# A change to a kernel

A Trainium2 kernel in raw Bass for eight cores. Each change is traced through the code before it is run; then its result is given, and at the end why.

## The inputs

From the reference program:

~~~python
D_MODEL = 1024
BATCH = 8
SEQ = 2048
DEPTH = 1
MEM_LEN = 256
EPS = 1e-6
RET_HEADS = 4
RET_DK = 128
RET_DV = 256
CHUNK = 128
ROPE_BASE = 10000.0
Q_W = RET_HEADS * RET_DK
V_W = RET_HEADS * RET_DV
LRU_WIDTH = 1024
LRU_BLOCKS = 8
LRU_BLOCK = LRU_WIDTH // LRU_BLOCKS
CONV_W = 4
LRU_C = 8.0
IN_W = 2 * Q_W + 2 * V_W + 2 * LRU_WIDTH
N_BRANCH = 2
D_FF = 2816
X_HEADS = 4
X_HD = D_MODEL // X_HEADS
kernel_name = "hybrid_retention_rglru_macaron_xattn"
def setup_inputs(seed: int = 0) -> dict:
    key = jax.random.key(seed)
    ks = iter(jax.random.split(key, 64))
    def nrm(shape, scale):
        return jax.random.normal(next(ks), shape, jnp.float32) * scale
    def gain(shape):
        return 1.0 + nrm(shape, 0.02)
    L, D = DEPTH, D_MODEL
    lam_a = jax.random.uniform(next(ks), (L, LRU_WIDTH), jnp.float32, 0.9, 0.999)
    return {
        "x": nrm((BATCH, SEQ, D), 1.0),
        "mem": nrm((BATCH, MEM_LEN, D), 1.0),
        "ffn1_norm": gain((L, D)),
        "ffn1_w1": nrm((L, D, D_FF), D ** -0.5),
        "ffn1_w3": nrm((L, D, D_FF), D ** -0.5),
        "ffn1_w2": nrm((L, D_FF, D), D_FF ** -0.5),
        "mix_norm": gain((L, D)),
        "w_in": nrm((L, D, IN_W), D ** -0.5),
        "ret_gn": gain((L, V_W)),
        "w_ret_o": nrm((L, V_W, D), V_W ** -0.5),
        "conv_w": nrm((L, CONV_W, LRU_WIDTH), CONV_W ** -0.5),
        "conv_b": nrm((L, LRU_WIDTH), 0.01),
        "w_rgate": nrm((L, LRU_BLOCKS, LRU_BLOCK, LRU_BLOCK), LRU_BLOCK ** -0.5),
        "b_rgate": nrm((L, LRU_WIDTH), 0.01),
        "w_igate": nrm((L, LRU_BLOCKS, LRU_BLOCK, LRU_BLOCK), LRU_BLOCK ** -0.5),
        "b_igate": nrm((L, LRU_WIDTH), 0.01),
        "lru_lambda": jnp.log(lam_a) - jnp.log1p(-lam_a),
        "w_lru_o": nrm((L, LRU_WIDTH, D), LRU_WIDTH ** -0.5),
        "w_branch_gate": nrm((L, D, N_BRANCH * D), D ** -0.5),
        "b_branch_gate": nrm((L, N_BRANCH * D), 0.01),
        "w_out": nrm((L, D, D), D ** -0.5),
        "xattn_norm": gain((L, D)),
        "mem_norm": gain((L, D)),
        "w_xq": nrm((L, D, D), D ** -0.5),
        "w_xk": nrm((L, D, D), D ** -0.5),
        "w_xv": nrm((L, D, D), D ** -0.5),
        "w_xo": nrm((L, D, D), D ** -0.5),
        "ffn2_norm": gain((L, D)),
        "ffn2_w1": nrm((L, D, D_FF), D ** -0.5),
        "ffn2_w3": nrm((L, D, D_FF), D ** -0.5),
        "ffn2_w2": nrm((L, D_FF, D), D_FF ** -0.5),
        "final_norm": gain((D,)),
    }
~~~

## The kernel

This version passes the check below. Parts that the changes do not touch are left out, as marked.

~~~python
import math
import heapq
import contextlib
import numpy as np
import concourse.bass as bass
import concourse.mybir as mybir
from concourse.bass_utils import run_bass_kernel_spmd
F32 = mybir.dt.float32
BF16 = mybir.dt.bfloat16
F16 = mybir.dt.float16
I32 = mybir.dt.int32
AF = mybir.ActivationFunctionType
# ... lines 13 to 31 left out
class H:
    __slots__ = ("name", "lw", "lr", "vb")
    def __init__(self, name="", vb=None):
        self.name = name
        self.vb = vb
        self.lw = None
        self.lr = []
class Op:
    __slots__ = ("eng", "fn", "id", "deps", "cost", "tab", "dma", "succ", "nd", "ready", "fin", "st", "touch",
                 "pos", "marked", "idx", "sem", "semval", "prev", "clock", "key", "tie")
class Banks:
    def __init__(self, prog, keep=1, cap=8):
        self.prog, self.keep, self.cap = prog, keep, cap
        self.tiles = []
    def next(self):
        v = len(self.prog.tiles)
        self.prog.tiles.append(self)
        self.tiles.append(v)
        self.prog.hb.append(H("bank", v))
        return v
class BankAPs:
    def __init__(self, nc, prog):
        self.t = [nc.alloc_psum_tensor("bank%d" % i, [128, 512], F32) for i in range(8)]
# ... lines 55 to 57 left out
class Prog:
    def __init__(self, plan=None):
        self.ops = []
# ... lines 61 to 63 left out
        self.bankmap = plan["bank"] if plan else None
        self.first = set()
        self.tie = None
    def add(self, eng, fn, reads=(), writes=(), cost=0.0, tab=None, dma=0):
        op = Op()
        op.eng, op.fn, op.id, op.cost, op.tab, op.dma = eng, fn, len(self.ops), cost, tab, dma
        deps = {}
        touch = set()
        for h in reads:
            if h.lw is not None:
                deps[h.lw.id] = h.lw
            if h.vb is not None:
                touch.add(h.vb)
                for r in h.lr:
                    if r.eng != eng:
                        deps[r.id] = r
        for h in writes:
            if h.lw is not None:
                deps[h.lw.id] = h.lw
            for r in h.lr:
                deps[r.id] = r
            if h.vb is not None:
                touch.add(h.vb)
# ... lines 87 to 91 left out
        op.deps = list(deps.values())
        op.touch = touch
        op.tie = self.tie
        self.ops.append(op)
        return op
    def schedule(self, plan=None):
        ops = self.ops
        for op in ops:
# ... lines 100 to 102 left out
        for op in ops:
# ... lines 104 to 106 left out
        for op in reversed(ops):
            m = 0.0
            for x in op.succ:
                v = bl[x.id] + lat(op, x.eng)
                if v > m:
                    m = v
            bl[op.id] = m + op.cost + (DMA_LAT if op.dma else 0.0)
            op.key = -bl[op.id]
        for op in ops:
            if op.tie is not None:
                op.key = min(op.key, op.tie.key)
# ... lines 118 to 124 stand in the diff
                if op.dma:
                    op.key = ls[op.id] - (2e9 if op.id in self.first else 1e9)
        nt = len(self.tiles)
        left = [0] * nt
        first = [None] * nt
        for op in ops:
            for v in op.touch:
                left[v] += 1
                if first[v] is None:
# ... lines 134 to 136 left out
        for v in range(nt):
            if first[v] is not None:
                assert first[v].id not in acq
                acq[first[v].id] = v
# ... lines 141 to 153 left out
        def can_take(op):
            v = acq[op.id]
# ... lines 156 to 164 left out
            b = min(free, key=lambda x: (freeat[x], x))
# ... lines 166 to 182 left out
        for op in ops:
# ... lines 184 to 186 left out
        def candidate(e):
            t = tfree[e]
            best = None
            for op in avail[e]:
# ... lines 191 to 198 left out
                elif e == "pe" and op.id in acq:
# ... lines 200 to 204 left out
                k = (st, op.key, op.id)
# ... lines 206 to 208 left out
        n = len(ops)
        stale = set(ENGS)
        while n:
# ... lines 212 to 227 left out
            if op.id in acq:
                v = acq[op.id]
# ... lines 230 to 236 left out
                if prevtile[b] is not None:
                    h = self.hb[prevtile[b]]
                    extra.setdefault(op.id, []).extend(x.id for x in ([h.lw] + h.lr))
# ... lines 240 to 247 left out
            if op.dma:
# ... lines 249 to 252 left out
                if gate is not None:
                    extra.setdefault(op.id, []).append(gate.id)
                w.append(op)
                s2 = max(end, ringfree[e])
                need = op.dma * DMA_NS_PER_B
                end = s2 + need
                for q in DMAQ:
                    if q != e:
                        other = min(need, max(0.0, ringfree[q] - s2))
# ... lines 262 to 288 left out
        self.span = max(op.fin for op in ops)
        self.order = order
        return {"order": {e: [o.id for o in order[e]] for e in ENGS}, "bank": phys, "extra": extra,
                "time": [(o.st, o.fin) for o in ops]}
    def latest(self, plan):
        ops = self.ops
# ... lines 295 to 298 left out
        later = [[] for _ in ops]
        for i, ds in plan["extra"].items():
            if not ops[i].dma:
                for d in ds:
                    later[d].append(i)
        ls = [0.0] * len(ops)
        st = plan["time"]
        span = max(f for _, f in st)
        for op in sorted(ops, key=lambda o: (-st[o.id][0], -o.id)):
            dur = op.cost + op.dma * DMA_NS_PER_B + (DMA_LAT if op.dma else 0.0)
            m = span - dur
            for x in op.succ:
                v = ls[x.id] - lat(op, x.eng) - dur
                if v < m:
                    m = v
            for i in later[op.id]:
                v = ls[i] - lat(op, ops[i].eng) - dur
                if v < m:
                    m = v
            if op.id in nxt:
                v = ls[nxt[op.id]] - op.cost
                if v < m:
                    m = v
            ls[op.id] = m
        return ls
    def apply(self, plan):
        ops = self.ops
        assert len(ops) == len(plan["time"])
        self.order = {e: [ops[i] for i in plan["order"][e]] for e in ENGS}
        for e in ENGS:
            for i, op in enumerate(self.order[e]):
                op.pos = i
        for op, (st, fin) in zip(ops, plan["time"]):
            op.st, op.fin = st, fin
        for i, ds in plan["extra"].items():
            have = {d.id for d in ops[i].deps}
            for d in ds:
                if d not in have:
                    ops[i].deps.append(ops[d])
    def emit(self, nc):
        self.apply(self.plan)
        order = self.order
        for op in self.ops:
# ... lines 342 to 354 left out
        total = len(self.ops)
        n = 0
        while n < total:
            moved = False
            for e in ENGS:
                while ptr[e] < len(order[e]):
                    op = order[e][ptr[e]]
                    if any(d.id not in done for d in op.deps):
# ... lines 363 to 365 left out
                    deps = list(op.deps)
                    if op.dma and op.prev is not None:
                        deps.append(op.prev)
                    deps.sort(key=lambda d: -d.fin)
# ... lines 370 to 388 left out
                    waits[op.id] = wl
# ... lines 390 to 395 left out
                    done.add(op.id)
# ... lines 397 to 407 left out
        with contextlib.ExitStack() as st:
# ... lines 409 to 411 left out
            def run(ename, eng):
                waited = {}
                for op in order[ename]:
                    ws = {}
                    for d in waits[op.id]:
# ... lines 417 to 420 left out
                        if waited.get(id(s), 0) >= v:
                            continue
                        waited[id(s)] = v
                        ws[id(s)] = (s, v)
# ... lines 425 to 439 left out
class View:
    __slots__ = ("ap", "hs")
    def __init__(self, ap, hs):
        self.ap = ap
        self.hs = list(hs)
def esize(dt):
    return 2 if dt in (BF16, F16) else 4
# ... lines 447 to 456 left out
    def buf(self, name, off, dt, n):
        es = esize(dt)
        off = int(round(off))
        assert off % 32 == 0 and off + n * es <= self.kb * 1024, (name, off, n)
        t = self.nc.alloc_sbuf_tensor_at(name, [128, n], dt, offset=self.base + off)
        return Buf(self, t, off, dt, n)
class Buf:
    def __init__(self, ar, t, off, dt, n):
        self.ar, self.t, self.off, self.dt, self.n = ar, t, off, dt, n
    def v(self, start=0, *shape):
        if not shape:
            shape = (self.n - start,)
        n = int(np.prod(shape))
        assert start + n <= self.n
        ap = self.t[:, start:start + n]
        if len(shape) == 2:
            ap = ap.rearrange("p (a b) -> p a b", a=shape[0])
        elif len(shape) == 3:
            ap = ap.rearrange("p (a b c) -> p a b c", a=shape[0], b=shape[1])
        es = esize(self.dt)
        b0 = self.off + start * es
        b1 = b0 + n * es
        return View(ap, self.ar.h[b0 // GRAN:(b1 - 1) // GRAN + 1])
T = 2048
D = 1024
KC = 8
TB = 512
NTB = 4
NM = 22
EPS = 1e-6
MEM = 256
# ... lines 488 to 493 left out
KB = 1024
# ... lines 495 to 511 left out
GKEEP = 1
RWU = 5
TR1 = 14
TR2 = 8
TR3 = 16
PASSES = 3
VERB = 0
GEV = [0, 1, 0, 1]
GCAP = 2
EARLY = 2
GSCHED = [0, 0, 0, 1, 1, 2, 2, 1, 1, 1, 1, 1, 1, 1, 1, 0]
MSCHED = [2, 4, 4, 4, 4] + [0] * 11
KT_DVE = True
# ... lines 525 to 531 stand in the diff
ORDER0 = "x0 r x1 w0 x2 x3 w1 x4 w2 x5 x6 x7 w3 x8 x9 w4 x10 x11 x12 x13 x14 x15"
WIN0 = 3
WAVE = 4
CHUNKS = [4] + [2] * 9
def act_cost(n, nap=0):
    return 120 + 0.9 * n + 93 * nap
def dve_cost(n, f=1.08):
    return 130 + f * n
def pool_cost(n, f=2.13):
    return 170 + f * n
# ... lines 542 to 544 left out
def build(stage=None):
    if stage is None:
        stage = STAGE
    _, P = record(stage, None)
    plan = P.schedule()
    best = P.span, plan
    for _ in range(PASSES):
# ... lines 552 to 556 left out
    P.span, plan = best
    build.prog = P
    nc, P = record(stage, plan)
    P.emit(nc)
    return nc
def record(stage, plan):
    nc = bass.Bass("TRN2", target_bir_lowering=False)
    P = Prog(plan)
    def dram(name, shape, kind="ExternalInput", dt=F32):
        return nc.dram_tensor(name, list(shape), dt, kind=kind).ap()
    x_d = dram("x", [T, D])
    mem_d = dram("mem", [MEM, D])
    w13_d = [dram("f%d_w13" % i, [NM, 128, 2 * KC * 128]) for i in (1, 2)]
    w2_d = [dram("f%d_w2" % i, [NM, 128, D]) for i in (1, 2)]
# ... lines 571 to 584 left out
    park_d = nc.dram_tensor("park", [T, D], F32).ap()
# ... lines 586 to 588 left out
    gate_d = nc.dram_tensor("gate_scr", [KC, 128, 2 * T], F16).ap()
# ... lines 590 to 592 left out
    h_park = [H("park%d" % i) for i in range(16)]
# ... lines 594 to 612 left out
    A = Arena(nc, ARENA_KB)
    banks = BankAPs(nc, P)
    hbk = P.hb
    X = A.buf("X", 0, F32, 16 * D)
    X2 = A.buf("X2", 96 * KB, F32, 8 * D)
    hTb = A.buf("hT", 64 * KB, BF16, NTB * KC * TB)
    hTh = A.buf("hTh", 64 * KB, F16, NTB * KC * TB)
    HID = [A.buf("HID%d" % i, o * KB, BF16, 4 * NM * 128) for i, o in enumerate((0, 22, 96, 118))]
    WS = [A.buf("WS%d" % i, (140 + 7 * i) * KB, F16, 28 * 128) for i in range(NSLOT)]
    WSB = [A.buf("WSB%d" % i, (140 + 7 * i) * KB, BF16, 2 * D) for i in range(NSLOT)]
    W2 = A.buf("W2", 154 * KB, BF16, NM * D)
# ... lines 624 to 629 stand in the diff
            self.hb = [A.buf("%sHB%d" % (name, i), o * KB, dt, D) for i, o in enumerate(offs)]
            self.junk = A.buf(name + "JK", junk * KB, BF16, D)
            self.hc = [A.buf("%sHC%d" % (name, i), o * KB, F16, D) for i, o in enumerate(offs)]
            self.dt = dt
            self.to = to or dt
            self.n = 0
            self.rowbuf = A.buf(name + "ROW", row * KB, F32, D)
    N1 = Norm("n1", (128, 130, 132, 134), 44, BF16, 60, F16)
    NX = Norm("nx", (56, 58), 199, BF16, 60)
    NQ = Norm("nq", (165, 167, 169, 171), 173, BF16, 112)
# ... lines 640 to 652 stand in the diff
    XW = A.buf("XW", 108 * KB, BF16, 2 * D)
    def xt(tt):
        return X.v(tt * D, D)
    def xh(tt, half):
        return X.v(tt * D + half * 512, 512)
    def hT(tb, k):
        return hTb.v((tb * KC + k) * TB, TB)
    def hT_tb(tb, b=None):
        return (b or hTb).v(tb * KC * TB, KC, TB)
    def hhs(tb, half=None):
        if half is None:
            return hTb.v(tb * KC * TB, KC * TB).hs
        return [hTb.v((tb * KC + k) * TB + half * 256, 256).hs[0] for k in range(KC)]
    def mm_group(out_ap, bank, pairs, extra_reads=(), cols=512, start=True, stop=True, skip=False, writes=()):
        def fn(e):
            ins = None
            n = len(pairs)
            for i, (l, r) in enumerate(pairs):
                ins = e.matmul(out_ap, l, r, start=(start and i == 0), stop=(stop and i == n - 1), skip_group_check=skip)
            return ins
        P.add("pe", fn, reads=extra_reads, writes=[hbk[bank]] + list(writes), cost=len(pairs) * mm_cost(cols))
# ... lines 674 to 687 left out
    def dve(fn, reads, writes, n, f=1.08):
        P.add("dve", fn, reads=reads, writes=writes, cost=dve_cost(n, f))
    def pool(fn, reads, writes, cost):
        P.add("pool", fn, reads=reads, writes=writes, cost=cost)
    def sp_dma(out, in_, reads, writes, nbytes):
        P.add("sp", lambda e: e.dma_start(out=out, in_=in_), reads=reads, writes=writes, cost=400, dma=nbytes)
# ... lines 694 to 704 left out
    def load_x(tt, after=()):
        v = x0(tt)
        sp_dma(v.ap, x_d[tt * 128:(tt + 1) * 128, :], list(after), v.hs, 128 * D * 4)
    ROWIDX = {"ffn1_norm": 0, "mix_norm": 1, "xattn_norm": 2, "ffn2_norm": 3, "final_norm": 4, "mem_norm": 5}
    def load_row(name, nb, after=()):
        v = nb.rowbuf.v()
        r = ROWIDX[name]
        sp_dma(v.ap, bass.AP(rows_d.tensor, r * D, [[0, 128], [1, D]]), list(after), v.hs, 128 * D * 4)
# ... lines 713 to 723 left out
    def tiny(out, in0, s1, s2, op0, op1=None):
        dve(lambda e: e.tensor_scalar(out, in0, s1, s2, op0) if op1 is None else e.tensor_scalar(out, in0, s1, s2, op0, op1),
            cst.hs, cst.hs, 1)
    def consts_late(gate):
# ... lines 728 to 733 left out
        sp_dma(pc.ap, prm_d, gate, pc.hs, 128 * NPCOL * 4)
# ... lines 735 to 764 left out
        act(cc(17), cc(16), AF.Exp, cst.hs, cst.hs, 1, tab=S_EXP)
        act(cc(18), cc(17), AF.Ln, cst.hs, cst.hs, 1, tab=S_LN, bias=cc(1), scale=-1.0)
# ... lines 767 to 774 left out
        dve(lambda e: e.tensor_tensor(io_g.ap, io_g.ap, io_h.ap, ALU.subtract), io_g.hs + io_h.hs, io_g.hs, 256)
        dve(lambda e: e.tensor_tensor(io_g.ap, io_g.ap, io_h.ap, ALU.subtract), io_g.hs + io_h.hs, io_g.hs, 256)
        dve(lambda e: e.scalar_tensor_tensor(epsr.ap, io_g.ap, cc(19), io_h.ap, ALU.mult, ALU.add),
            io_g.hs + io_h.hs + cst.hs, epsr.hs, 256)
        for h in range(4):
            lo = cc(1) if h == 0 else cc(10 + h)
            dve(lambda e, lo=lo, h=h: e.tensor_tensor(cc(20 + h), lo, cc(11 + h), ALU.subtract), cst.hs, cst.hs, 1)
            dve(lambda e, h=h: e.tensor_scalar(sel.ap[:, h * 128:(h + 1) * 128], onesb.ap, cc(20 + h), None, ALU.mult),
                onesb.hs + cst.hs, sel.hs, 128)
    def centre_v(h):
        w = WVS.v(0, KC, 256)
        m = WVM.v()
        o = WVB.v(0, KC, 256)
        sp_dma(WVS.v().ap, wv_d[h], [], w.hs, 128 * KC * 256 * 4)
        dve(lambda e: e.tensor_reduce(m.ap, w.ap, mybir.AxisListType.X, ALU.add), w.hs, m.hs, KC * 256)
        dve(lambda e: e.tensor_scalar(m.ap, m.ap, 1.0 / 256.0, None, ALU.mult), m.hs, m.hs, 8)
        mb = bass.AP(m.ap.tensor, m.ap.offset, [list(m.ap.ap[0]), [1, KC], [0, 256]])
        dve(lambda e: e.tensor_tensor(o.ap, w.ap, mb, ALU.subtract), w.hs + m.hs, o.hs, KC * 256)
# ... lines 793 to 799 stand in the diff
                dve(lambda e: e.tensor_scalar(c.ap, a.ap, math.pi, -TWO_PI, ALU.is_gt, ALU.mult), a.hs, c.hs, TB, 0.6)
            else:
                dve(lambda e: e.tensor_scalar(c.ap, a.ap, -math.pi, TWO_PI, ALU.is_lt, ALU.mult), a.hs, c.hs, TB, 0.6)
            dve(lambda e: e.tensor_tensor(a.ap, c.ap, a.ap, ALU.add), a.hs + c.hs, a.hs, TB)
        def clamp():
            dve(lambda e: e.tensor_scalar(a.ap, a.ap, PI_LO, -PI_LO, ALU.min, ALU.max), a.hs, a.hs, TB, 0.6)
        pool(lambda e: e.iota(bi.ap, [[1, TB]], base=tb * TB, channel_multiplier=0), [], b.hs, 1000)
        dve(lambda e: e.tensor_copy(a.ap, bi.ap), b.hs, a.hs, TB, 0.6)
        dve(lambda e: e.tensor_scalar(a.ap, a.ap, cc(4), None, ALU.mult), a.hs + cst.hs, a.hs, TB, 0.6)
        dve(lambda e: e.tensor_scalar(bi.ap, a.ap, 1.0 / TWO_PI, None, ALU.mult), a.hs, b.hs, TB, 0.6)
# ... lines 810 to 815 left out
        act(b.ap, a.ap, AF.Sin, a.hs, b.hs, TB, tab=S_SIN)
        dve(lambda e: e.tensor_scalar(b.ap, b.ap, cc(5), None, ALU.mult), b.hs + cst.hs, b.hs, TB, 0.6)
        sp_dma(rope_d[1][:, tb * TB:(tb + 1) * TB], b.ap, b.hs, [h_rope[1][tb]], 128 * TB * 4)
# ... lines 819 to 821 left out
        act(c.ap, a.ap, AF.Sin, a.hs, c.hs, TB, tab=S_SIN)
        sp_dma(rope_d[0][:, tb * TB:(tb + 1) * TB], c.ap, c.hs, [h_rope[0][tb]], 128 * TB * 4)
# ... lines 824 to 826 left out
        hs = [h_stat[j]]
# ... lines 828 to 832 left out
    def norm_T(nb, src, row, j, dst_ap, dst_hs, bk):
# ... lines 834 to 837 left out
        dve(lambda e: e.scalar_tensor_tensor(hb.ap, src.ap, r, row.ap, ALU.mult, ALU.mult),
            src.hs + rh + row.hs, hb.hs, D)
        if bk is None:
# ... lines 841 to 847 left out
        b = bk.next()
# ... lines 849 to 861 left out
    def norm_x(nb, src, tt, row, bk):
        tb, j = divmod(tt, 4)
        d = hT_tb(tb, hTh if nb.to is F16 else hTb)
        norm_T(nb, src, row, tt, d.ap[:, :, j * 128:(j + 1) * 128], hhs(tb, j // 2), bk)
    out_ops = []
    def final_tile(src, tt, row):
        r, rh = rstd_of(NE, src.ap, src.hs, tt)
        o = OST.v((tt % 2) * D, D)
        dve(lambda e: e.scalar_tensor_tensor(o.ap, src.ap, r, row.ap, ALU.mult, ALU.mult),
            src.hs + rh + row.hs, o.hs, D)
        sp_dma(out_d[tt * 128:(tt + 1) * 128, :], o.ap, o.hs, [h_out], 128 * D * 4)
        out_ops.append(P.ops[-1])
    MORDER = [0, 1, 2] + list(range(11, 16)) + list(range(3, 11)) + list(range(16, 22))
    class FFN:
# ... lines 876 to 880 left out
        def load13(self, after=((), ())):
# ... lines 882 to 886 left out
            for r in range(2):
                v = raw.v(r * D, D)
                wdma(v.ap, w13_d[self.which][m][:, r * D:(r + 1) * D], list(after[r]), v.hs, 128 * D * 4)
# ... lines 890 to 892 left out
            b12, b22, b11, b21 = (s.v(i * 512, 512) for i in (2, 3, 0, 1))
            t2, t3, t4 = (s.v(i * 512, 512) for i in (4, 5, 6))
            self.pend = [(t3, b22, b12), (b12, b12, b11), (t2, b22, b12), (t4, b21, t2)]
# ... lines 896 to 899 left out
        def wsum(self, m, pend=None):
            for d, x, y in pend or self.pend:
                f = (lambda e, d=d, x=x, y=y: e.tensor_tensor(d.ap, x.ap, y.ap, ALU.subtract))
# ... lines 903 to 906 left out
        def load2(self, m):
            v = W2.v(m * D, D)
            wdma(v.ap, w2_d[self.which][m], [], v.hs, 128 * D * 4)
        def sums(self, p):
            a, b = 2 * p, 2 * p + 1
            q = [hTh.v((t * KC + 4 * k) * TB, 4 * TB) for t in (a, b) for k in range(2)]
            s1, s2, s4 = (SUM[p].v(i * 4 * TB, 4 * TB) for i in range(3))
            for d, x, y, op in ((s1, q[2], q[3], ALU.add), (q[2], q[0], q[2], ALU.subtract), (s2, s1, q[0], ALU.subtract),
                                (s4, q[1], s2, ALU.subtract)):
                dve(lambda e, d=d, x=x, y=y, op=op: e.tensor_tensor(d.ap, x.ap, y.ap, op), x.hs + y.hs, d.hs, 4 * TB, 0.55)
        def unit(self, m, p, bk):
            a, b = 2 * p, 2 * p + 1
            s = WS[m % NSLOT]
            def mov(i):
                if i < 0:
                    return [SUM[p].v((-1 - i) * 4 * TB + k * TB, TB) for k in range(4)]
                t, h = divmod(i, 2)
                return [hTh.v(((a + t) * KC + 4 * h + k) * TB, TB) for k in range(4)]
            def prod(bank, w, i, start):
                wv = s.v(w * 512, 4, 128)
                mv = mov(i)
                hs = list(wv.hs)
                for x in mv:
                    hs += x.hs
                mm_group(banks[bank][:, :], bank, [(wv.ap[:, k, :], mv[k].ap) for k in range(4)], hs, start=start, skip=True)
# ... lines 932 to 934 left out
            al, be, ep = bk.next(), bk.next(), bk.next()
            def cp(e):
                act(e.ap, banks[al][:, :], AF.Copy, [hbk[al]], e.hs, TB)
            def addb(e, bank):
                dve(lambda g: g.tensor_tensor(e.ap, banks[bank][:, :], e.ap, ALU.add), [hbk[bank]] + e.hs, e.hs, TB)
            def hid(t):
                f = HID[t].v(0, 4, NM * 128).ap[:, :, m * 128:(m + 1) * 128]
                hs = []
                for j in range(4):
                    hs += HID[t].v(j * NM * 128 + m * 128, 128).hs
                return f, hs
            prod(al, 0, 0, True)
            cp(e1)
            prod(be, 1, 1, True)
            addb(e1, be)
            act(e1.ap, e1.ap, AF.Silu, e1.hs, e1.hs, TB, tab=S_SILU)
            prod(al, 4, -2, False)
            cp(e2)
            prod(ep, 5, 2, True)
            prod(al, 2, -1, False)
            cp(e4)
            addb(e4, ep)
            prod(al, 3, -3, False)
            ha, hha = hid(a)
            bv = banks[al][:, :].rearrange("p (j c) -> p j c", j=4)
            e1v = e1.ap.rearrange("p (j c) -> p j c", j=4)
            dve(lambda g: g.tensor_tensor(ha, bv, e1v, ALU.mult), [hbk[al]] + e1.hs, hha, TB)
            prod(ep, 6, 3, False)
            addb(e2, ep)
            act(e2.ap, e2.ap, AF.Silu, e2.hs, e2.hs, TB, tab=S_SILU)
            hb_, hhb = hid(b)
# ... lines 966 to 968 left out
        def plain(self, m, t, bk):
            s = WS[m % NSLOT]
            u = self.units
            self.units += 1
            e1 = EV[(u % 3) * 3].v()
            b1, b3 = bk.next(), bk.next()
            for r, b in ((0, b1), (1, b3)):
                wv = s.v(r * D, KC, 128)
                for hf in range(2):
                    c = slice(hf * 256, (hf + 1) * 256)
                    mm_group(banks[b][:, c], b, [(wv.ap[:, k, :], hTh.v((t * KC + k) * TB, TB).ap[:, c]) for k in range(KC)],
                             wv.hs + hhs(t, hf), cols=256)
            act(e1.ap, banks[b1][:, :], AF.Silu, [hbk[b1]], e1.hs, TB, tab=S_SILU)
            f = HID[t].v(0, 4, NM * 128).ap[:, :, m * 128:(m + 1) * 128]
            hs = []
            for j in range(4):
                hs += HID[t].v(j * NM * 128 + m * 128, 128).hs
            bv = banks[b3][:, :].rearrange("p (j c) -> p j c", j=4)
            ev = e1.ap.rearrange("p (j c) -> p j c", j=4)
            dve(lambda g: g.tensor_tensor(f, bv, ev, ALU.mult), [hbk[b3]] + e1.hs, hs, TB)
        def up(self, side=()):
            bk = Banks(P, 2)
            side = list(side)
            npl = NPLAIN if self.which == 0 else 0
            for t in range(2):
                for m in range(npl):
                    self.plain(m, t, bk)
            self.sums(0)
            done = [0, 0]
            def go(p):
# ... lines 999 to 1001 left out
                if p or m >= npl:
                    self.unit(m, p, bk)
                done[p] += 1
                if p == 1 and self.n13 < NM:
# ... lines 1006 to 1011 left out
            while done[1] < NM:
                go(1)
                if done[0] < NM:
                    go(0)
            for m in MORDER:
                self.load2(m)
        def down(self, src_d, hsrc, post, side=()):
            bk = Banks(P, 2)
            side = list(side)
            def xload(tt):
                v = XR.v((tt % 3) * D, D)
                sp_dma(v.ap, src_d[tt * 128:(tt + 1) * 128, :], [hsrc[tt]] if hsrc else [], v.hs, 128 * D * 4)
                return v
            def mms(tt, half, b, ms, start, stop):
                tb, j = divmod(tt, 4)
                pairs, hs = [], []
                for m in ms:
                    hd = HID[tb].v(j * NM * 128 + m * 128, 128)
                    w = W2.v(m * D + half * 512, 512)
                    pairs.append((hd.ap, w.ap))
                    hs += hd.hs + w.hs
                mm_group(banks[b][:, :], b, pairs, hs, start=start, stop=stop, skip=True)
            def fin(tt, bs):
                v = xload(tt)
                for half in range(2):
                    xv = XR.v((tt % 3) * D + half * 512, 512)
                    dve(lambda e, b=bs[half], xv=xv: e.scalar_tensor_tensor(xv.ap, banks[b][:, :], 0.5, xv.ap, ALU.mult, ALU.add),
                        [hbk[bs[half]]] + xv.hs, xv.hs, 512)
                post(tt, v)
            bs = [[bk.next(), bk.next()] for _ in range(WAVE)]
            i = 0
            for n in CHUNKS:
                for tt in range(WAVE):
                    for half in range(2):
                        mms(tt, half, bs[tt][half], MORDER[i:i + n], i == 0, i + n == NM)
                i += n
            for tt in range(WAVE):
                fin(tt, bs[tt])
            for tt in range(WAVE, 16):
                bt = [bk.next(), bk.next()]
                for half in range(2):
                    mms(tt, half, bt[half], MORDER, True, True)
                fin(tt, bt)
                if side:
# ... lines 1056 to 1061 stand in the diff
        row = [None]
        mt_all = MT.v(0, KC, MEM)
        def jn(mt):
            def f():
                if mt == 0:
                    row[0] = load_row("mem_norm", NM_, gate)
                s = MST.v(0, D)
                sp_dma(s.ap, mem_d[mt * 128:(mt + 1) * 128, :], gate, s.hs, 128 * D * 4)
                norm_T(NM_, s, row[0], mt, mt_all.ap[:, :, mt * 128:(mt + 1) * 128], mt_all.hs, bk_side)
# ... lines 1071 to 1073 left out
        def jproj(src_d, dst, fp):
            def f():
                b = bk_side.next()
                for j in range(2):
                    fc = 2 * fp + j
                    w = XW.v(j * D, KC, 128)
                    wdma(XW.v(j * D, D).ap, src_d[fc], gate, w.hs, 128 * D * 4)
                    mm_group(banks[b][:, j * 256:(j + 1) * 256], b,
# ... lines 1082 to 1089 left out
        def jM(h):
            def f():
# ... lines 1092 to 1097 left out
                for kp in range(4):
                    b = bk_side.next()
                    for j in range(2):
                        kt = 2 * kp + j
                        xk = [XKT.v((2 * h + e_) * MEM, MEM) for e_ in range(2)]
                        mm_group(banks[b][:, j * 256:(j + 1) * 256], b,
# ... lines 1104 to 1107 left out
                sp_dma(m_dr[:, h * KC * MEM:(h + 1) * KC * MEM], MT.v().ap, MT.v().hs, [h_md[h]], 128 * KC * MEM * 2)
            return f
        def jV(h):
            def f():
# ... lines 1112 to 1116 left out
                for mc in range(2):
                    for half in range(2):
                        b = bk_side.next()
                        xv = [XVT.v((2 * h + e_) * MEM + mc * 128, 128) for e_ in range(2)]
                        mm_group(banks[b][:, :], b,
                                 [(xv[e_].ap, ws[e_].ap[:, half * 512:(half + 1) * 512]) for e_ in range(2)],
                                 ws[0].hs + ws[1].hs + xv[0].hs + xv[1].hs)
                        d = MT.v(mc * D + half * 512, 512)
                        dve(lambda e, b=b, d=d: e.tensor_copy(d.ap, banks[b][:, :]), [hbk[b]], d.hs, 512)
                sp_dma(v_dr[:, h * 2 * D:(h + 1) * 2 * D], MT.v().ap, MT.v().hs, [h_vd[h]], 128 * 2 * D * 2)
# ... lines 1127 to 1162 left out
    def lru_stages():
        bk = Banks(P)
# ... lines 1165 to 1169 left out
        def bufs(u):
            c, hf = divmod(u, 2)
            return c, hf, XC.v((u % 2) * 1024, 1024), TR.v((u % 2) * 1024, 1024)
        def stA(u):
            c, hf, xc, tr = bufs(u)
# ... lines 1175 to 1187 left out
            for j in range(2):
                tb = 2 * hf + j
                b = bk.next()
                mm_group(banks[b][:, :], b, [(w.ap[:, 0, k, :], hT(tb, k).ap) for k in range(KC)], w.hs + hhs(tb))
# ... lines 1192 to 1201 left out
            for gi, (dst, base) in enumerate(((tr, 16), (ti, 24))):
                for j in range(2):
                    b = bk.next()
                    mm_group(banks[b][:, :], b, [(wg.ap[:, gi, :], xcb.ap[:, j * TB:(j + 1) * TB])], xcb.hs + wg.hs)
# ... lines 1206 to 1208 left out
        def stG(u):
            c, hf, xc, tr = bufs(u)
            w = LW.v((c % 2) * LWN, 2, KC, 128)
            for j in range(2):
                tb = 2 * hf + j
                b = bk.next()
                mm_group(banks[b][:, :], b, [(w.ap[:, 1, k, :], hT(tb, k).ap) for k in range(KC)], w.hs + hhs(tb))
                d = GG.v(j * TB, TB)
                act(d.ap, banks[b][:, :], AF.Gelu_apprx_tanh, [hbk[b]], d.hs, TB, tab=S_GELU)
        def stB(u):
            c, hf, xc, tr = bufs(u)
# ... lines 1220 to 1239 left out
    def ret_load(p, after=()):
        v = RW[p]
        for i, src in ((0, wqk_d), (2, wg_d)):
            for q in range(2):
                n = KC * 512 // 2
                wq = v.v(i * KC * 512 + q * n, n)
                wdma(wq.ap, src[p][:, q * n:(q + 1) * n], list(after), wq.hs, 128 * n * 4)
        wq = v.v(KC * 512, KC * 512)
        sp_dma(wq.ap, wvc_d[p], list(after) + [h_wvc[2 * p], h_wvc[2 * p + 1]], wq.hs, 128 * KC * 512 * 2)
    def ret_steps():
        bkp = Banks(P)
        bkm = Banks(P, 2)
        bks = Banks(P)
        sbank = [None]
        bkstate = Banks(P)
        def qk(p, tb):
# ... lines 1256 to 1258 left out
            sp_dma(cs.ap, rope_d[0][:, tb * TB:(tb + 1) * TB], [h_rope[0][tb]], cs.hs, 128 * TB * 4)
            sp_dma(sn.ap, rope_d[1][:, tb * TB:(tb + 1) * TB], [h_rope[1][tb]], sn.hs, 128 * TB * 4)
            for i in range(4):
                b = bkp.next()
                mm_group(banks[b][:, :], b, [(w.ap[:, k, i * 128:(i + 1) * 128], hT(tb, k).ap) for k in range(KC)],
                         w.hs + hhs(tb))
                t1 = T12.v(0, TB)
                t2 = T12.v(TB, TB)
                dve(lambda e, b=b, t1=t1: e.tensor_tensor(t1.ap, banks[b][:, :], cs.ap, ALU.mult), [hbk[b]] + cs.hs, t1.hs, TB)
                dve(lambda e, b=b, t2=t2: e.tensor_tensor(t2.ap[0:64, :], banks[b][64:128, :], sn.ap[64:128, :], ALU.mult),
# ... lines 1269 to 1283 left out
        def block(p, d):
# ... lines 1285 to 1339 left out
            bs = bks.next()
            for h in range(2):
# ... lines 1342 to 1366 left out
                def fsum(e, h=h, sq=sq):
                    so = banks[bs][:, h * 256:(h + 1) * 256]
# ... lines 1369 to 1372 left out
                P.add("pe", fsum, reads=sq.hs + onesb.hs + sel.hs + epsr.hs, writes=[hbk[bs]], cost=3 * mm_cost(256))
# ... lines 1374 to 1384 left out
            act(rs.ap, banks[bs][:, :], AF.Ln, [hbk[bs]], rs.hs, 512, tab=S_LN, scale=1.0 / 256.0)
            act(rs.ap, rs.ap, AF.Exp, rs.hs, rs.hs, 512, tab=S_EXP, scale=-0.5)
            for h in range(2):
# ... lines 1388 to 1391 left out
                rb = bass.AP(rs.ap.tensor, rs.ap.offset + h * 256, [list(rs.ap.ap[0]), [0, 2], [1, 256]])
# ... lines 1393 to 1396 left out
    for i, o in enumerate((56, 16, 96, 24, 32)):
        GSP.append((A.buf("GW%d" % i, o * KB, BF16, 2 * D), A.buf("GU%d" % i, (o + 4) * KB, F16, 4 * TB)))
    def gate_piece():
        bk = Banks(P, GKEEP, GCAP)
        cnt = [0]
        def f(oc, br, place):
# ... lines 1403 to 1408 left out
            for tb in range(NTB):
                b = bk.next()
                mm_group(banks[b][:, :], b, [(w.ap[:, k, :], hT(tb, k).ap) for k in range(KC)], w.hs + hhs(tb))
# ... lines 1412 to 1417 left out
                sp_dma(gate_d[oc][:, o:o + TB], u.ap, u.hs, [h_gd[oc]], 128 * TB * 2)
        return f
    GIN = [A.buf("GIN%d" % i, o * KB, F16, 2 * T) for i, o in enumerate((112, 64, 72, 80))]
    TW = [A.buf("TW%d" % i, o * KB, BF16, 2 * KC * 128) for i, o in enumerate((120, 124, 88, 92, 112, 116))]
# ... lines 1422 to 1424 left out
    MS = A.buf("MS", 186 * KB, BF16, 4 * KC * MEM)
# ... lines 1426 to 1428 left out
    def tail():
        bk = Banks(P)
# ... lines 1431 to 1435 left out
        def load(oc):
# ... lines 1437 to 1439 left out
            sp_dma(g.ap, gate_d[oc], [h_gd[oc]], g.hs, 128 * 2 * T * 2)
# ... lines 1441 to 1443 left out
        for oc in range(KC):
# ... lines 1445 to 1448 left out
            if oc == 4:
                sp_dma(MS.v().ap, m_dr, h_md, MS.v().hs, 128 * 8192 * 2)
            w = tw(oc).v(0, 2, KC, 128)
            for tb in range(NTB):
                ts_ = []
                for br in range(2):
                    by = bk.next()
# ... lines 1456 to 1459 left out
                    mm_group(banks[by][:, :], by, [(w.ap[:, br, k, :], sv[k].ap) for k in range(KC)], w.hs + hs)
# ... lines 1461 to 1472 left out
        row = load_row("xattn_norm", NQ)
        for tt in range(16):
            v = xt(tt)
            sp_dma(v.ap, park_d[tt * 128:(tt + 1) * 128, :], [h_park[tt]], v.hs, 128 * D * 4)
        bko = Banks(P)
        for tt in range(16):
            tb, j = divmod(tt, 4)
            for half in range(2):
                b = bko.next()
                hs = []
                pairs = []
                for k in range(KC):
                    m = mg(tb, k)
                    w = WO.v(k * D + half * 512, 512)
                    pairs.append((m.ap[:, j * 128:(j + 1) * 128], w.ap))
                    hs += m.hs + w.hs
                mm_group(banks[b][:, :], b, pairs, hs)
                xv = xh(tt, half)
                dve(lambda e, b=b, xv=xv: e.scalar_tensor_tensor(xv.ap, banks[b][:, :], 0.5, xv.ap, ALU.mult, ALU.add),
                    [hbk[b]] + xv.hs, xv.hs, 512)
            norm_x(NQ, xt(tt), tt, row, None if tt >= TR2 else bkT)
# ... lines 1494 to 1496 left out
    def xattn(post, pump):
        bks = Banks(P)
        bko = Banks(P)
        ci = [0]
        def scores(tb):
            for h in range(4):
# ... lines 1503 to 1505 left out
                for mc in range(2):
                    b = bks.next()
                    ms = MS.v(h * KC * MEM, KC, MEM)
                    mm_group(banks[b][:, :], b, [(ms.ap[:, k, mc * 128:(mc + 1) * 128], hT(tb, k).ap) for k in range(KC)],
                             ms.hs + hhs(tb))
                    act(pe_.ap[:, mc, :], banks[b][:, :], AF.Exp, [hbk[b]], pe_.hs, TB, tab=S_EXP, scale=1.0 / 16.0)
                b = bks.next()
                mm_group(banks[b][:, :], b, [(onesb.ap, pe_.ap[:, mc, :]) for mc in range(2)], pe_.hs + onesb.hs)
# ... lines 1514 to 1517 left out
                rib = bass.AP(ri.ap.tensor, ri.ap.offset, [list(ri.ap.ap[0]), [0, 2], [1, TB]])
                dve(lambda e, px=px, pe_=pe_, rib=rib: e.tensor_tensor(px.ap, pe_.ap, rib, ALU.mult), pe_.hs + ri.hs, px.hs, 2 * TB)
        def outp(tb):
            for j in range(4):
                tt = tb * 4 + j
                for half in range(2):
                    b = bko.next()
                    pairs = []
                    hs = []
                    for h in range(4):
# ... lines 1528 to 1530 left out
                        for mc in range(2):
                            pairs.append((px.ap[:, mc, j * 128:(j + 1) * 128], vp.ap[:, mc, half * 512:(half + 1) * 512]))
                    mm_group(banks[b][:, :], b, pairs, hs)
                    xv = xh(tt, half)
                    dve(lambda e, b=b, xv=xv: e.tensor_tensor(xv.ap, banks[b][:, :], xv.ap, ALU.add),
                        [hbk[b]] + xv.hs, xv.hs, 512)
                post(tt)
        sp_dma(VP.v().ap, v_dr, h_vd, VP.v().hs, 128 * 8192 * 2)
        scores(0)
        pump(5)
        for tb in range(NTB):
# ... lines 1542 to 1544 left out
    bkT = Banks(P)
# ... lines 1546 to 1548 left out
    for name in ORDER0.split():
        after = landed[-WIN0] if len(landed) >= WIN0 else []
        if name == "r":
            row = load_row("ffn1_norm", N1, after)
            landed.append(list(row.hs))
        elif name[0] == "x":
            load_x(int(name[1:]), after)
            landed.append(list(x0(int(name[1:])).hs))
        else:
            f1.load13((after, after))
            landed.append(list(WS[(f1.n13 - 1) % NSLOT].v(0, 2 * D).hs))
    P.first.update(o.id for o in P.ops if o.dma)
    for tt in range(16):
        norm_x(N1, x0(tt), tt, row, bkT)
    def park(v, tt):
        sp_dma(park_d[tt * 128:(tt + 1) * 128, :], v.ap, v.hs, [h_park[tt]], 128 * D * 4)
    f1.up()
    mixrow = load_row("mix_norm", NX)
    def post1(tt, v):
# ... lines 1568 to 1577 stand in the diff
    qk, gate_, block = ret_steps()
    stA(0)
    stG(0)
    steps = []
    for p in range(2):
        for tb in range(NTB):
            i = p * NTB + tb
            nxt = divmod(i + 1, NTB) if i < 7 else None
            steps.append([lambda p=p, tb=tb: block(p, 2 * tb)])
# ... lines 1587 to 1613 left out
    tail()
    f2 = FFN(1)
    rowf = load_row("ffn2_norm", NF)
    def post2(tt):
        norm_x(NF, xt(tt), tt, rowf, None if tt < TR3 else bkT)
        park(xt(tt), tt)
    def pump(n):
        for i in range(3):
            f2.load13()
# ... lines 1623 to 1629 stand in the diff
            last.deps.append(o)
    return nc, P
def _tile_kf(w, nf):
    d, f = w.shape
    return np.ascontiguousarray(w.reshape(KC, 128, f // nf, nf).transpose(2, 1, 0, 3)).reshape(f // nf, 128, KC * nf)
def pack(inputs):
    g = {k: np.asarray(v, dtype=np.float32) for k, v in inputs.items()}
    sh = {}
    def w(n):
        a = g[n]
        return a[0]
    for i, f in ((1, "ffn1"), (2, "ffn2")):
# ... lines 1642 to 1644 left out
        sh["f%d_w2" % i] = np.ascontiguousarray(w(f + "_w2").reshape(NM, 128, D))
# ... lines 1646 to 1669 left out
def kernel(**inputs):
# ... lines 1671 to 1680 left out
    res = run_bass_kernel_spmd(nc, maps, core_ids=list(range(n)))
    return np.stack([np.asarray(r["out"]) for r in res.results], axis=0).astype(np.float32)
~~~

## The check

Each version is built for the chip and then run in the instruction-level simulator with its race detector on. The run must end, and the outputs must be finite and agree with the reference within bounds. A version can fail by a data race, a semaphore race, a deadlock, NaN or inf, wrong values, a read of memory that it has not written, or a refusal by the build. The simulator fills memory that was never written with NaN and refuses most reads of bytes that still belong to an earlier tile. The race detector takes semaphore waits and drains, with what follows from them, as order. Queue order serves between TensorE's matmuls and transposes, except in the row-tile case below; on another engine it does not order a compute instruction's write after an earlier compute instruction's read, whatever the distance. It also counts as data races, when nothing orders them, two engines on one PSUM bank and 32-partition quadrant, reads included; two matmuls from different row tiles of one tiling mode into one bank and quadrant; and two Pool instructions in which different Q7 cores both read or both write the same 16 partitions, the cores being counted from each operand's start partition. A wait on an engine's compute instruction covers its earlier compute instructions. Most reads of SBUF or PSUM bytes last written under another tensor's name are refused, padding included.

## Change 1, to the kernel above

~~~diff
--- before.py
+++ after.py
@@ -118,7 +118,7 @@
         if JIT:
             rnd = {s: np.random.RandomState(s).rand(len(ops)) for s in set(SEEDS)}
             for op in ops:
-                op.key += JIT * rnd[SEEDS[op.id * len(SEEDS) // len(ops)]][op.id]
+                op.key += JIT * rnd[SEEDS[min(op.id * 40 // 4963, len(SEEDS) - 1)]][op.id]
         if plan is not None:
             ls = self.latest(plan)
             for op in ops:
@@ -525,7 +525,7 @@
 NSLOT = 5
 LEAD = 4
 LEAD2 = 3
-SEEDS = [332, 332, 109, 109, 109, 109, 467, 233, 122, 109, 109, 109, 109, 109, 451, 585, 109, 109, 205, 109, 109, 435, 980, 544, 954, 178, 415, 86, 732, 784, 592, 283, 436, 844, 109, 860, 109, 109, 109, 109]
+SEEDS = [109, 109, 109, 109, 109, 109, 109, 109, 109, 109, 109, 109, 109, 109, 109, 109, 109, 109, 109, 109, 109, 109, 109, 109, 109, 109, 109, 109, 109, 109, 109, 109, 109, 109, 109, 109, 109, 109, 109, 109]
 JIT = 3000.0
 TDVE = 5
 NPLAIN = 5
@@ -624,6 +624,11 @@
     SUM = [A.buf("SUM%d" % i, o * KB, F16, 3 * 4 * TB) for i, o in enumerate((175, 44))]
     EV = [A.buf("EV%d" % i, o * KB, F32, TB) for i, o in enumerate((187, 189, 191, 193, 195, 197, 199, 56, 58))]
     XR = A.buf("XR", 44 * KB, F32, 3 * D)
+    XR4 = A.buf("XR4", 44 * KB, F32, 4 * D)
+    W2H = A.buf("W2H", 154 * KB, F16, NM * D)
+    HIDH = [A.buf("HIDH%d" % i, o * KB, F16, 4 * NM * 128) for i, o in enumerate((0, 22, 96, 118))]
+    DT = [A.buf("DT%d" % i, o * KB, F16, NM // 2 * 512) for i, o in enumerate((64, 75, 140))]
+    DS = [A.buf("DS%d" % i, o * KB, F16, 3 * NM // 2 * 128) for i, o in enumerate((8, 86))]
     OST = A.buf("OST", 0, F32, 2 * D)
     class Norm:
         def __init__(self, name, offs, junk, dt, row, to=None):
@@ -640,13 +645,13 @@
     NF = Norm("nf", (165, 167, 169, 171), 173, BF16, 136, F16)
     NE = Norm("ne", (), 199, BF16, 60)
     NM_ = Norm("nm", (44,), 46, BF16, 116)
-    RT = A.buf("RT", 0, F32, 4 * TB)
+    RT = [A.buf("RT%d" % i, o * KB, F32, TB) for i, o in enumerate((40, 42, 152))]
     IO0 = A.buf("IO0", 136 * KB, I32, 128)
     IOI = A.buf("IOI", 16 * KB, I32, 256)
     IOF = A.buf("IOF", 17 * KB, F32, 3 * 256)
-    WVS = A.buf("WVS", 8 * KB, F32, KC * 256)
-    WVB = A.buf("WVB", 20 * KB, BF16, KC * 256)
-    WVM = A.buf("WVM", 24 * KB, F32, KC)
+    WVS = A.buf("WVS", 140 * KB, F32, KC * 256)
+    WVB = A.buf("WVB", 148 * KB, BF16, KC * 256)
+    WVM = A.buf("WVM", 39 * KB, F32, KC)
     MT = A.buf("MT", 96 * KB, BF16, KC * MEM)
     XKT = A.buf("XKT", 100 * KB, BF16, KC * MEM)
     XVT = A.buf("XVT", 104 * KB, BF16, KC * MEM)
@@ -793,7 +798,7 @@
         dst = wvc_d[h // 2].rearrange("p (k f) -> p k f", k=KC)[:, :, (h % 2) * 256:(h % 2 + 1) * 256]
         sp_dma(dst, o.ap, o.hs, [h_wvc[h]], 128 * KC * 256 * 2)
     def rope_piece(tb):
-        a, b, c = (RT.v(i * TB, TB) for i in range(3))
+        a, b, c = (r.v() for r in RT)
         bi = View(b.ap.bitcast(I32), b.hs)
         def wrap(gt):
             if gt:
@@ -1056,6 +1061,95 @@
                     P.tie = P.ops[-1]
                     side.pop(0)()
                     P.tie = None
+        def down_blocks(self, src_d, hsrc, post):
+            bk = Banks(P, 2)
+            NH = NM // 2
+            KW = NH * 128
+            def xload(tt):
+                v = XR4.v((tt % 4) * D, D)
+                sp_dma(v.ap, src_d[tt * 128:(tt + 1) * 128, :], [hsrc[tt]] if hsrc else [], v.hs, 128 * D * 4)
+                return v
+            def addx(tt, half, bank):
+                xv = XR4.v((tt % 4) * D + half * 512, 512)
+                dve(lambda e: e.scalar_tensor_tensor(xv.ap, banks[bank][:, :], 0.5, xv.ap, ALU.mult, ALU.add),
+                    [hbk[bank]] + xv.hs, xv.hs, 512)
+            def plain(tt, half, b, ms, start, stop):
+                tb, j = divmod(tt, 4)
+                pairs, hs = [], []
+                for m in ms:
+                    hd = HID[tb].v(j * NM * 128 + m * 128, 128)
+                    w = W2.v(m * D + half * 512, 512)
+                    pairs.append((hd.ap, w.ap))
+                    hs += hd.hs + w.hs
+                mm_group(banks[b][:, :], b, pairs, hs, start=start, stop=stop, skip=True)
+            bs = [[bk.next(), bk.next()] for _ in range(WAVE)]
+            i = 0
+            for n in CHUNKS:
+                for tt in range(WAVE):
+                    for half in range(2):
+                        plain(tt, half, bs[tt][half], MORDER[i:i + n], i == 0, i + n == NM)
+                i += n
+            for tt in range(WAVE):
+                v = xload(tt)
+                for half in range(2):
+                    addx(tt, half, bs[tt][half])
+                post(tt, v)
+            def w2(buf, k, m, half):
+                return buf.v((k * NH + m) * D + half * 512, 512)
+            def tt2(d, x, y, op, n):
+                dve(lambda e: e.tensor_tensor(d.ap, x.ap, y.ap, op), x.hs + y.hs, d.hs, n, 0.6)
+            def wide(d, x, n):
+                dve(lambda e: e.tensor_copy(d.ap, x.ap), x.hs, d.hs, n, 0.35)
+            for m in range(NH):
+                b11, b12, b21, b22 = (w2(W2, k, m, h) for k in range(2) for h in range(2))
+                t1, b22h = w2(W2H, 0, m, 1), w2(W2H, 1, m, 1)
+                t2, t3, t4 = (DT[q].v(m * 512, 512) for q in range(3))
+                tt2(t3, b22, b12, ALU.subtract, 512)
+                tt2(t1, b12, b11, ALU.subtract, 512)
+                tt2(t2, b22, t1, ALU.subtract, 512)
+                tt2(t4, b21, t2, ALU.subtract, 512)
+                wide(b22h, b22, 512)
+            def hid(bufs, tt, k):
+                tb, j = divmod(tt, 4)
+                return bufs[tb].v(j * NM * 128 + k * KW, KW)
+            for p in range(WAVE // 2, 8):
+                a, b = 2 * p, 2 * p + 1
+                va, vb = xload(a), xload(b)
+                a11, a12, a21, a22 = hid(HID, a, 0), hid(HID, a, 1), hid(HID, b, 0), hid(HID, b, 1)
+                s3, a22h = hid(HIDH, b, 0), hid(HIDH, b, 1)
+                s1, s2, s4 = (DS[p % 2].v(q * KW, KW) for q in range(3))
+                tt2(s1, a21, a22, ALU.add, KW)
+                tt2(s2, s1, a11, ALU.subtract, KW)
+                tt2(s3, a11, a21, ALU.subtract, KW)
+                tt2(s4, a12, s2, ALU.subtract, KW)
+                wide(a22h, a22, KW)
+                al, be, ep = bk.next(), bk.next(), bk.next()
+                def prod(bank, l, w, start):
+                    hs = list(l.hs)
+                    for x in w:
+                        hs += x.hs
+                    mm_group(banks[bank][:, :], bank, [(l.ap[:, m * 128:(m + 1) * 128], w[m].ap) for m in range(NH)], hs,
+                             start=start, skip=True)
+                def row(buf, k, h):
+                    return [w2(buf, k, m, h) for m in range(NH)]
+                def tq(q):
+                    return [DT[q].v(m * 512, 512) for m in range(NH)]
+                prod(al, a11, row(W2, 0, 0), True)
+                addx(a, 0, al)
+                prod(be, a12, row(W2, 1, 0), True)
+                addx(a, 0, be)
+                prod(al, s2, tq(0), False)
+                addx(b, 0, al)
+                prod(ep, s3, tq(1), True)
+                addx(b, 1, ep)
+                prod(al, s1, row(W2H, 0, 1), False)
+                addx(b, 1, al)
+                prod(ep, a22h, tq(2), False)
+                addx(b, 0, ep)
+                post(b, vb)
+                prod(al, s4, row(W2H, 1, 1), False)
+                addx(a, 1, al)
+                post(a, va)
     bk_side = Banks(P)
     def mem_jobs(gate):
         jobs = []
@@ -1568,10 +1662,10 @@
         norm_x(NX, v, tt, mixrow, None if tt < TR1 else bkT)
         park(v, tt)
     side = [lambda: consts_late([])]
+    for h in range(4):
+        side.append(lambda h=h: centre_v(h))
     for tb in range(NTB):
         side.append(lambda tb=tb: rope_piece(tb))
-    for h in range(4):
-        side.append(lambda h=h: centre_v(h))
     f1.down(x_d, None, post1, side)
     ret_load(0)
     stA, stG, stB = lru_stages()
@@ -1623,7 +1717,7 @@
     xattn(post2, pump)
     f2.up()
     fr = load_row("final_norm", NE)
-    f2.down(park_d, h_park, lambda tt, v: final_tile(v, tt, fr))
+    f2.down_blocks(park_d, h_park, lambda tt, v: final_tile(v, tt, fr))
     last = P.add("sp", None, reads=[], writes=[h_out])
     for o in out_ops:
         if o not in last.deps:
~~~

### Trace

1. The diff, hunk by hunk.
 - Key jitter: the seed index becomes `min(op.id * 40 // 4963, len(SEEDS) - 1)`.
 - `SEEDS`: forty entries, all 109.
 - New buffers: XR4 (44 KB, 16 KB), W2H and HIDH (F16 names over W2 and HID), DT (64, 75, 140 KB; 11 KB each), DS (8, 86 KB; 8.25 KB each).
 - RT: one buffer at 0 becomes three of 2 KB at 40, 42 and 152 KB. WVS moves 8 to 140 KB, WVB 20 to 148 KB, WVM 24 to 39 KB.
 - `rope_piece` takes a, b, c from the RT list.
 - `down_blocks`: a new method with 8 banks for the wave, then 3 per row pair.
 - The side list: the four `centre_v` jobs move ahead of the four `rope_piece` jobs.
 - `f2.down` becomes `f2.down_blocks`.

2. Jitter. The index is clamped at 39 and all seeds are equal, so only priorities change. Dependencies come from `add`, not from keys. This affects timing only.

3. Algebra of `down_blocks`. The names b11, b12, b21, b22 unpack as (k,h) = 00, 01, 10, 11. Then t1 = b12-b11, t2 = b22-t1, t3 = b22-b12, t4 = b21-t2; s1 = a21+a22, s2 = s1-a11, s3 = a11-a21, s4 = a12-s2.
 - (a,0) receives a11·b11 and then `be` = a12·b21.
 - `al` after `prod(al, s2, tq(0), False)` is U2 = a11·b11 + s2·t2, added to (b,0).
 - `ep` = s3·t3 is added to (b,1); `al` then holds U2 + s1·t1 and is also added to (b,1).
 - `ep` plus a22·t4 is added to (b,0).
 - `al` plus s4·b22 is added to (a,1).
 These are the four Winograd outputs, with t4 carrying the reversed sign. The values agree.

4. Do in-place F16 names read bytes owned by the BF16 names? t3 reads b12 first, then t1 writes W2H(0,m,1) over b12. t2 reads b22 before `wide(b22h, b22, 512)` replaces it. Later products read W2 only at half 0, and W2H only at half 1. For pair 2 (tt 4, 5), s1 reads a21, then s3 overwrites a21 under HIDH; s4 reads a12, which stays under HID; a22 becomes a22h after s1. Every later read uses the name of the last writer. Each matmul pairs BF16 with BF16 or F16 with F16. The overlap of each in-place op is exact, not shifted. Closed.

5. Places in `down_blocks`. DS0 runs from 8192 to 16640 bytes, inside HID0 (0 to 22528), whose tiles 0 to 3 are all consumed by the wave recorded earlier. OST occupies 0 to 8192, below DS0. DS1 ends at 94.25 KB, below HID2 at 96 KB. DT2 ends at 151 KB, below W2 at 154 KB. XR4 ends at 60 KB, where the NE row begins. Slots for pair 2 are 0 and 1, for pair 3 they are 2 and 3, for pair 7 they are 2 and 3. Shared granule handles order each reuse.

6. PSUM in `down_blocks`. `al`, `be` and `ep` are separate virtual banks. Each first product has start=True and later ones False. The Trainium skill's PSUM page states that a matmul without `first_mm` accumulates where the bit is set, and no other group opens in that bank in between. Each `addx` reads `hbk[bank]`, and the next product writes the same handle, so read and overwrite are ordered.

7. The side jobs and their moved scratch. In `down`, after `fin(tt, bt)`, the lines are `if side:`, `P.tie = P.ops[-1]`, `side.pop(0)()`, `P.tie = None`: one job per tile from tt = 4. By hand, before the change: tt 4 consts_late; tt 5 to 8 rope; tt 9 to 12 centre_v. After it: tt 4 consts_late; tt 5, 6, 7, 8 centre_v(0..3); tt 9 to 12 rope. Which HID tiles are still unread when each job is recorded?

8. RT under the new order. RT0 and RT1 occupy 40 to 44 KB, in HID1. Rope first runs after tt = 9, and HID1 serves tt 4 to 7. RT2 at 152 to 154 KB begins where WVB (148 to 152 KB) ends and stops where W2 begins. Nothing there is still needed from HID1.

9. WVS and WVB under the new order. They cover 140 to 152 KB, the area of WS0 and WS1. `f1.up` has recorded its products before `down` starts, and `down` reads only HID, W2 and XR. `wv_d` is loaded by DMA into WVS before the reduction reads it. Closed.

10. WVM under the new order. WVM is at 39 KB = 39936 bytes, eight F32, to 39968. HID1 starts at 22528; one row tile is 22·128·2 = 5632 bytes. Its tiles start at 22528 (tt 4), 28160 (tt 5), 33792 (tt 6) and 39424 (tt 7, to 45056). So WVM lies 512 bytes into tile 7: element 256, that is m = 2, columns 0 to 15. Is tile 7 read by then? centre_v(0) is recorded after tt 5 and centre_v(1) after tt 6; the products of tt 7 come after both.

11. Could dependencies close it? `tensor_reduce` writes `m.hs`, the same arena handles as `HID[1].v(3*22*128 + 2*128, 128)`. So it waits for the instruction that wrote those bytes of HID1, and becomes `h.lw`. The matmuls of tt 7, whose `hs += hd.hs + w.hs` names those handles, then wait for the WVM writes. The order is enforced, but it is the wrong order on every schedule: tile 7 at m = 2 is read after WVM has replaced 32 bytes per partition. With the old place, 24 KB fell in tile 4 and the old jobs ran after tt 9.

12. First symptom. No race exists, since handles order the pair. The matmul of tt 7 reads BF16 bytes under the name HID1 that were last written under WVM. The check refuses such a read before any value is compared. No unseen line can restore tile 7, because the recording order and the offsets are printed.

13. Weighing. The block product, its aliases and its banks close. The WVM placement combined with the earlier `centre_v` jobs is certain on every schedule and occurs in the first feed-forward, well before `down_blocks`. The forecast is a refused read of bytes belonging to another tensor; wrong values would be the result only if the refusal were absent.

Verdict before the run: it reads memory that it has not written, or goes out of bounds (chance of passing: 4 in 100).

### Result

The version read memory that it had not written, or went out of bounds.

~~~text
RuntimeError: Attempt to read data for sbuf tensor HID1_48 (id: 24) accessed memory that's potentially conflicting with
  - WVM_136 (line 461, 
~~~

## Trying a fix

Step 10 found this: HID1_48 (id: 24) is HID1, read by tile 7's products, and WVM_136 (line 461, then cut) is the scratch at 39 KB. The repair needs bytes outside unread HID tiles; 152 KB lies behind WVB, in space RT2 uses only after the last `centre_v`.

~~~diff
--- before.py
+++ after.py
@@ -652,5 +652,5 @@
     WVS = A.buf("WVS", 140 * KB, F32, KC * 256)
     WVB = A.buf("WVB", 148 * KB, BF16, KC * 256)
-    WVM = A.buf("WVM", 39 * KB, F32, KC)
+    WVM = A.buf("WVM", 152 * KB, F32, KC)
     MT = A.buf("MT", 96 * KB, BF16, KC * MEM)
     XKT = A.buf("XKT", 100 * KB, BF16, KC * MEM)
~~~

WVM's 32 bytes now follow WVB, which ends at 152 KB, and stop before W2 at 154 KB. They lie in the old WS1 slot, whose reads `f1.up` has recorded. RT2 shares them only in the later rope jobs, which write `c` before reading it, and arena handles order that reuse. RT0 and RT1 touch tile 7 only after tt 9. The remaining risk is a hidden fault or the accuracy of the F16 products in `down_blocks`. Chance of passing: 86 in 100.

The patched version passed the check.

The patch cures the fault, as the run confirms: `WVM` no longer overlaps an unread `HID1` tile. The patched version was not run on a chip. It keeps the change whole, with `centre_v` ahead of `rope_piece`. It gives up a little independence, since the first `rope_piece` write of `RT2` now waits for the last read of `WVM`. The jitter and `down_blocks` hunks passed only together with the rest, so neither is proven alone. That the rope jobs write `c` before they read it rests in part on the left-out lines 810 to 815; the pass agrees with it, since a read there of bytes last written under `WVM` would be refused.

## Why change 1 failed

The rule that decides the case is the check's: most reads of bytes last written under another tensor's name are refused, the read by the matmul of tt 7 among them. Before the change `WVM` stood at 24 KB, in the tile of tt 4, and the first `centre_v` job was recorded after tt 9, when every product of `f1.down` that reads `HID1` had been recorded.

A chip would be harmed too, by the code: the handles order the overwrite before the read, so tt 7 would multiply the bytes of the F32 means that `centre_v` computes, read as BF16, in place of 16 hidden values per partition.

The trace in hindsight. The forecast before the change's run was right. Step 10 decided it: 39936 − 39424 = 512, together with the job order of step 7, puts `WVM` inside tile 7 before tt 7 reads it. Step 11 rightly adds that the handles enforce this wrong order, so no schedule avoids it. Recounted, steps 7, 10 and 11 hold. Step 2 goes too far in saying that dependencies come from `add` and not from keys, and that only timing changes: the keys steer `schedule`, which also picks the banks and collects the `extra` dependencies that `apply` appends. The failure does not turn on this.

The patched version's pass settles, for the simulator, the doubts that steps 3 to 6 closed on `down_blocks`, and the placement of `WVS` and `WVB` in step 9, since it keeps them all. Step 11 leans on the left-out lines 87 to 91 of `add` for a write becoming `h.lw`; the message, which finds the `WVM` write before the `HID1` read, agrees with it.

To carry over. When side jobs are reordered and their scratch moved into a buffer that is being consumed tile by tile, place each scratch buffer's bytes in a tile number and compare that tile's last read with the loop trip after which the job is recorded; handles that order the pair do not make the order right.
